# A change to a kernel

A Trainium2 kernel in raw Bass. Each change is traced through the code before it is run; then its result is given, and at the end why.

## The inputs

From the reference program:

~~~python
D_MODEL = 1024
BATCH = 1
SEQ = 512
DEPTH = 4
DEC_BATCH = 8
DEC_SEQ = 8
PAST_LEN = 1024
PAGE_SIZE = 128
N_MIXERS = 3
N_GMLP_LAYERS = (DEPTH + 2) // 3
N_CONV_LAYERS = (DEPTH + 1) // 3
N_MLA_LAYERS = DEPTH // 3
ALPHA = (2.0 * DEPTH) ** 0.25
BETA = (8.0 * DEPTH) ** -0.25
LN_EPS = 1e-5
RMS_EPS = 1e-6
GMLP_DIM = 2 * D_MODEL
GMLP_GROUPS = 8
GMLP_CHUNK = 128
CONV_WIDTH = 31
MLA_HEADS = 8
MLA_Q_RANK = 384
MLA_KV_RANK = 256
MLA_NOPE = 128
MLA_ROPE = 64
MLA_V = 128
ROPE_THETA = 10000.0
Q_BLOCK = 128
MLA_SCALE = (MLA_NOPE + MLA_ROPE) ** -0.5
FFN_DIM = ((8 * D_MODEL + 3 * 256 - 1) // (3 * 256)) * 256
kernel_name = 'hybrid_gmlp_conformer_mla_adaln_deepnorm_step'
~~~

## The kernel

This version passes the check below. Parts that the changes do not touch are left out, as marked.

~~~python
from contextlib import ExitStack
import numpy as np
import concourse.bass as bass
from concourse import mybir
F32 = mybir.dt.float32
F32R = mybir.dt.float32r
I32 = mybir.dt.int32
ACT = mybir.ActivationFunctionType
ALU = mybir.AluOpType
AX = mybir.AxisListType
P = 128
D = 1024
KT = D // P
SEQ = 512
DEC_B, DEC_T = 8, 8
NS = DEC_B * DEC_T
TOK = SEQ + NS
HALF = TOK // 2
HP = SEQ - HALF
TT = 5
DEPTH = 4
NC = 1 + DEC_B
ADA_M = 6 * KT
FFN = 2816
GDIM = 2048
GROUPS = 8
# ... lines 27 to 39 left out
UNIT = 1024
SLOTS, BANKS = 5, 4
# ... lines 42 to 50 left out
RING_T = 4
# ... lines 52 to 57 left out
    def up(self, k=1):
        self.n += k
        return self.n
# ... lines 61 to 64 left out
def half_cols(h):
    return slice(h * HALF, (h + 1) * HALF)
def trunk(nc, A, O):
    ctx = ExitStack()
    with ctx:
        def sem(name):
            return ctx.enter_context(nc.semaphore(name))
        top = [-(-nc.sbuf_base // 64) * 64]
        def at(name, shape, dt, offset):
            return nc.alloc_sbuf_tensor_at(name, shape, dt, offset=offset)
        def size(shape):
            n = 4
            for s in shape[1:]:
                n *= s
            return -(-n // 64) * 64
        def sb(name, shape, dt=F32):
            t = at(name, shape, dt, top[0])
            top[0] += size(shape)
            return t
        def region(nbytes):
            start = top[0]
            top[0] += nbytes
            return start
        class Place:
            def __init__(self, start, nbytes, tag):
                self.at, self.end, self.tag = start, start + nbytes, tag
            def __call__(self, name, shape, dt=F32):
                t = at(name, shape, dt, self.at)
                self.at += size(shape)
                assert self.at <= self.end, (self.tag, name, self.at - self.end)
                return t
        ident = sb("ident", [P, P])
        ones = sb("ones", [P, P])
        xa = sb("xa", [P, KT, TOK])
        par = sb("par", [P, C_END])
        cs = sb("cs", [P, RING_T, KT, NC])
        cb = sb("cb", [P, RING_T, KT, NC])
        ag = sb("ag", [P, 2 * DEPTH + 1, KT])
        ab = sb("ab", [P, 2 * DEPTH + 1, KT])
        gate = sb("gate", [P, RING_T, KT, NC])
        cact = sb("cact", [P, KT, CP])
        mtmp = sb("mtmp", [P, KT, NC])
        ada_row = sb("ada_row", [P, 512])
        epsl = sb("epsl", [P, 2])
        smt = sb("smt", [P, NS])
        pt_sb = sb("pt_sb", [1, DEC_B * PAGES], I32)
        w_hi_at = top[0]
        w_hi = sb("w_hi", [P, SLOTS, UNIT], F32R)
        w_lo = sb("w_lo", [P, SLOTS, UNIT], F32R)
        w_raw = at("w_raw", [P, SLOTS, UNIT], F32, top[0] - size([P, SLOTS, UNIT]))
        HB = 2 * KT * TOK * 4
        h_at = region(HB)
        h_hi = at("h_hi", [P, KT, TOK], F32R, h_at)
        h_lo = at("h_lo", [P, KT, TOK], F32R, h_at + HB // 2)
        a_at = region(HB)
        a_hi = at("a_hi", [P, KT, TOK], F32R, a_at)
        a_lo = at("a_lo", [P, KT, TOK], F32R, a_at + HB // 2)
        LNB = 4 * TOK * 8
# ... lines 123 to 136 left out
        SB = nc.sbuf_usable_end - s_at
        HFB = 2 * 4 * HALF * 4
        hf_at = s_at + (SB - HFB) // 64 * 64
        hf = at("hf", [P, 2, 4, HALF], F32, hf_at)
        sp0 = Place(s_at, SB, "setup")
        x_in = sp0("x_in", [P, TT, D])
        stage = sp0("stage", [P, 4, P])
        sp1 = Place(s_at, SB, "gmlp")
        v_sb = sp1("v_sb", [P, TT, GDIM])
        wsT = sp1("wsT", [P, GROUPS, P])
# ... lines 147 to 155 stand in the diff
        ws_raw = ga("ws_raw", [P, GROUPS, P])
        wss_raw = ga("wss_raw", [NS, GROUPS, P])
        tril = ga("tril", [P, P])
        ada_w0 = ga("ada_w0", [P, ADA0, 2048])
        bst = ga("bst", [P, TT, GROUPS, 6])
        sp2 = Place(s_at, SB, "conv")
        full = sp2("full", [P, 2, FULL])
        yc = sp2("yc", [P, KT, TOK])
        stT = sp2("stT", [P, KT, DEC_B * CTX])
        snew = sp2("snew", [P, 2, NS])
# ... lines 166 to 224 left out
        pb = ctx.enter_context(nc.psum_tensor("pb", [P, 8, 512], F32))
# ... lines 226 to 234 left out
        acc_ready = sem("acc_ready")
        acc_free = sem("acc_free")
        aux_ready = sem("aux_ready")
        aux_free = sem("aux_free")
# ... lines 239 to 248 left out
        a_ready = sem("a_ready")
# ... lines 250 to 255 left out
        yc_ready = sem("yc_ready")
        var_ready = sem("var_ready")
        std_ready = sem("std_ready")
        sg_ready = sem("sg_ready")
        v_ready = sem("v_ready")
        ws_in = sem("ws_in")
# ... lines 262 to 267 stand in the diff
        full_ready = sem("full_ready")
        wd_ready = sem("wd_ready")
        diag_free = sem("diag_free")
        diag_ready = sem("diag_ready")
        st_ready = sem("st_ready")
        d_ready = sem("d_ready")
# ... lines 274 to 294 left out
        def one(t, m, cols=slice(None)):
            return t[:, m, cols]
        def per_row(t, e, m):
            r = t[:, e % RING_T, m, :]
            return r[:, 0:1], r[:, 1:NC].unsqueeze(2).to_broadcast([P, DEC_B, DEC_T])
        def bt(ap):
            return ap.rearrange("p (b t) -> p b t", b=DEC_B)
# ... lines 302 to 322 left out
        plan = Plan()
# ... lines 324 to 327 left out
        def plan_down_norm(w, k0, kt, by_half=False):
# ... lines 329 to 434 left out
        def _(sp):
# ... lines 436 to 445 left out
            for name in ("conv_b_pw1", "conv_b_dw", "conv_ln_g", "conv_ln_b", "conv_b_pw2", "c_prompt", "c_sample"):
                src = A[name].rearrange("l (m c) -> (l m) c", c=P)
# ... lines 448 to 451 left out
            for dst, src in loads:
                sp.dma_start(dst, src).then_inc(const_in, 16)
            U = Tally()
            def load_to(end):
                while U.n < end:
                    u = U.n
                    s = u % SLOTS
                    if u >= SLOTS:
                        sp.wait_ge(acc_ready, plan.freed[u - SLOTS])
                    at_ = 0
                    for src in plan.srcs[u]:
                        words = src.shape[1] * src.shape[2]
                        sp.dma_start(w_raw[:, s, at_:at_ + words].rearrange("p (k n) -> p k n", k=src.shape[1]), src
                                     ).then_inc(raw_full[s], 16)
                        at_ += words
                    U.up()
# ... lines 468 to 478 left out
            def ffn(l):
# ... lines 480 to 491 left out
                load_to(plan.mark[l, "end"])
            ada_to(0, KT)
            a_n = Tally()
            for l in range(DEPTH):
                j, t = l // 3, 2 * l
                if l % 3 == 0:
                    for gg in range(GROUPS):
                        load_to(plan.mark[l, "v", gg])
                        if l == 0:
                            ada_to(0, KT + sum(ADA_V[:gg]) + ADA0)
                    sp.wait_ge(h_ready, 4 * t + 4)
                    for ph in range(2):
                        for g in range(4 * ph, 4 * ph + 4):
                            load_to(plan.mark[l, ph, 2 * (g % 4)])
                            sp.wait_ge(a_ready, 8 + a_n.n - 4)
                            for n, name in enumerate(("gmlp_ln_g", "gmlp_ln_b")):
                                sp.dma_start(gbt[:, g % 2, n, :], A[name][j, g * 256:(g + 1) * 256]
                                             .partition_broadcast(P)).then_inc(gb_full[g % 2], 16)
                            sp.dma_start(bsb[:, g % 2, :], A["gmlp_b_s"][j, g:g + 1, :]
                                         .broadcast_to([P, P])).then_inc(gb_full[g % 2], 16)
                            a_n.up(4)
                elif l % 3 == 1:
                    a_n.up(16)
                else:
                    load_to(plan.mark[l, "q"])
# ... lines 517 to 535 left out
                    sp.wait_ge(nm_ready, 4 * HEADS + DEC_B // 2)
# ... lines 537 to 549 left out
            for n in range(2):
                sp.wait_ge(vo_done[n], VOUTS * 16 + 16)
            sp.wait_ge(kv_out, 64)
        @block.gpsimd
        def _(pool):
# ... lines 555 to 565 left out
            U = Tally()
# ... lines 567 to 607 left out
        def _(pe):
            pe.sem_inc(diag_free, 2)
            U, G, X, AR, PR, AT, AB = [Tally() for _ in range(7)]
            def take_units(k):
                pe.wait_ge(split_full, U.n + k)
                slots = [(U.n + n) % SLOTS for n in range(k)]
                U.up(k)
                return slots
            def mm(out, lhsT, rhs, start, stop):
                return nc.tensor.matmul(out, lhsT, rhs, start=start, stop=stop)
# ... lines 618 to 639 left out
            def acc_bank():
                pe.wait_ge(acc_free, G.n + 1)
                return G.n % BANKS
            def aux_bank():
                pe.wait_ge(aux_free, X.n + 1)
                return BANKS + X.n % BANKS
            def product(out, ks, w_at, m_hi, m_lo, w_moves=False):
                n = len(ks)
                for q, k in enumerate(ks):
                    s, cols = w_at(k)
# ... lines 650 to 655 left out
            def half_product(slot, kt, h, act, waits=None, a_waits=None):
                b = acc_bank()
                hi, lo = act
                if waits is not None or a_waits is not None:
                    for k in range(kt):
                        if k % 4 == 0 and a_waits is None:
                            pe.wait_ge(h_ready, 4 * waits + 2 * h + k // 4 + 1)
                        elif k % 4 == 0:
                            pe.wait_ge(a_ready, 8 + a_waits + 8 * h + k + 4)
                        for e, (w, a) in enumerate(((w_hi, hi), (w_hi, lo), (w_lo, hi))):
                            last = mm(pb[:, b, 0:HALF], w[:, slot, k * P:(k + 1) * P], a[:, k, half_cols(h)],
                                      k == 0 and e == 0, k == kt - 1 and e == 2)
                else:
                    last = product(pb[:, b, 0:HALF], range(kt), lambda k: (slot, slice(k * P, (k + 1) * P)),
                                   lambda k: hi[:, k, half_cols(h)], lambda k: lo[:, k, half_cols(h)])
                last.then_inc(acc_ready, 1)
                G.up()
            def transposes(parts):
                b = aux_bank()
                for n, (c0, src) in enumerate(parts):
                    rows, cols = src.shape
# ... lines 677 to 686 stand in the diff
            def two_banks(t, h):
                banks = []
                for _ in range(2):
                    banks.append(aux_bank())
                    X.up()
                stat_banks[t, h] = banks
                return [pb[:, b, 0:HALF] for b in banks]
            def second_stats():
                mean_p, sq_p = two_banks(NT.n, 1)
                cols = half_cols(1)
# ... lines 697 to 700 left out
                mm(mean_p, ones[:], part[:, 0, 1, cols], False, True).then_inc(mean_ready, 1)
                mm(sq_p, ones[:], part[:, 1, 1, cols], False, True).then_inc(aux_ready, 1)
# ... lines 703 to 706 left out
            def first_four(t, h, step, units=None):
                for part_ in range(2):
                    pe.wait_ge(h_ready, 4 * t + 2 * h + part_ + 1)
                    for i in range(4):
                        if part_ == 0:
                            if units is not None and i % 2 == 0:
                                units(i // 2)
                            pe.wait_ge(acc_free, G.n + i + 1)
                        for k in range(4 * part_, 4 * part_ + 4):
                            last = step(i, k, (G.n + i) % BANKS)
                        if part_:
                            last.then_inc(acc_ready, 1)
# ... lines 719 to 741 left out
            def conv_stats(h):
                mean_p, sq_p = two_banks("conv", h)
                cols = half_cols(h)
# ... lines 745 to 751 left out
            def down_norm(kt, turn=False, by_half=False):
                slots = []
                for m in range(4):
                    slots += take_units(1)
                    if by_half:
                        half_product(slots[m], kt, 0, (a_hi, a_lo), a_waits=AR.n - 16)
                        continue
                    for h in range(2):
                        pe.wait_ge(a_ready, 8 + AR.n - 1 + h)
                        half_product(slots[m], kt, h, (a_hi, a_lo))
                    if turn and m == 1:
                        ada_turn()
                if by_half:
                    for s in slots:
                        half_product(s, kt, 1, (a_hi, a_lo), a_waits=AR.n - 16)
                slots = []
                for m in range(4):
                    slots += take_units(1)
                    half_product(slots[m], kt, 0, (a_hi, a_lo))
                mean_p, sq_p = two_banks(NT.n, 0)
                cols = half_cols(0)
                pe.wait_ge(part_ready, PT.n + 1)
                mm(mean_p, ones[:], part[:, 0, 0, cols], True, False)
                mm(sq_p, ones[:], part[:, 1, 0, cols], True, False)
                b = acc_bank()
                for k in range(kt):
                    for e, (w, a) in enumerate(((w_hi, a_hi), (w_hi, a_lo), (w_lo, a_hi))):
                        last = mm(pb[:, b, 0:HALF], w[:, slots[0], k * P:(k + 1) * P], a[:, k, half_cols(1)],
                                  k == 0 and e == 0, k == kt - 1 and e == 2)
                    if k == kt // 2 - 1:
                        pe.wait_ge(part_ready, PT.n + 3)
                        mm(mean_p, ones[:], part[:, 0, 1, cols], False, False)
                        pe.wait_ge(y_ready, YR.n + 4)
                        mm(mean_p, ones[:], xa[:, 7, cols], False, True).then_inc(mean_ready, 1)
                        mm(sq_p, ones[:], part[:, 1, 1, cols], False, False)
                        pe.wait_ge(sq_ready, SQ.n + 4)
                        mm(sq_p, ones[:], sq[:, 7, cols], False, True).then_inc(aux_ready, 1)
                last.then_inc(acc_ready, 1)
                G.up()
                for m in range(1, 4):
                    half_product(slots[m], kt, 1, (a_hi, a_lo))
            def gate_up(first, count, wait_h, fresh, more):
# ... lines 794 to 798 left out
                for m in range(2 * fresh, count):
                    s_a, s_b = take_units(2)
                    for h in range(2):
                        for s in (s_a, s_b):
                            half_product(s, KT, h, (h_hi, h_lo))
# ... lines 804 to 806 left out
            for n, rows in enumerate((P, DEPTH * ADA_M - P, P, C_END - C_PW1)):
                transposes([(0, stage[0:rows, n, :])])
            for tt in range(TT):
                rows = P if tt < 4 else NS
                for q in range(2):
                    transposes([(i * P, x_in[0:rows, tt, (4 * q + i) * P:(4 * q + i + 1) * P]) for i in range(4)])
# ... lines 813 to 818 stand in the diff
                for h in range(2):
                    first_tokens(t, h, slots, (256, 256))
                for n, (gg, tt) in enumerate(first_order(GROUPS)):
                    if n < 8:
                        if l == 0 and (gg, tt) == (0, TT - 1):
                            ada_pairs(ADA_V[0])
                        continue
                    if gg not in slots:
                        slots[gg] = take_units(2)
                    b = acc_bank()
                    product(pb[:, b, 0:256], range(KT),
                            lambda k: (slots[gg][k // 4], slice(k % 4 * 256, k % 4 * 256 + 256)),
                            lambda k: h_hi[:, k, token_tile(tt)], lambda k: h_lo[:, k, token_tile(tt)],
                            w_moves=True).then_inc(acc_ready, 1)
# ... lines 833 to 866 stand in the diff
                t = 2 * l
                def state_turns():
                    pe.wait_ge(st_in_full, 48)
                    transposes([(k * CW, wd_in[:, k * P:(k + 1) * P]) for k in range(KT)])
                    for k in range(KT):
                        transposes([(n * 4 * CTX, st_in[:, n, k * P:(k + 1) * P]) for n in range(2)])
# ... lines 873 to 876 left out
                for m in range(KT):
# ... lines 878 to 888 left out
                    last.then_inc(aux_ready, 1)
# ... lines 890 to 897 left out
            def tok_major(chunk, tt, kts, hi, lo):
                slots, slot_of, n = chunk
                b = acc_bank()
                product(pb[:, b, 0:n], range(kts),
                        lambda k: (slots[slot_of(k)[0]], slice(slot_of(k)[1] * n, (slot_of(k)[1] + 1) * n)),
                        lambda k: hi[:, k, token_tile(tt)], lambda k: lo[:, k, token_tile(tt)],
                        w_moves=True).then_inc(acc_ready, 1)
                G.up()
            def mla(l):
# ... lines 907 to 921 left out
                for k in range(6):
                    def src(tt):
# ... lines 924 to 1081 left out
            for tt in range(TT):
                pe.wait_ge(xa_ready, 16 * 2 * DEPTH + (8 if tt < 2 else 16))
                cols = slice(tt * P, min((tt + 1) * P, TOK))
# ... lines 1085 to 1092 left out
        def _(act):
            fn = nc.scalar.activation
            G, Q, SV, VNA, KA = Tally(), Tally(), Tally(), Tally(), Tally()
# ... lines 1096 to 1103 left out
            def down_norm():
                square(0, 4, 0)
                square(0, 4, 1)
                square(4, 7, 0)
                square(7, 8, 0)
                G.up(16)
# ... lines 1110 to 1115 left out
            def apply(t, early, loads=None):
                for h in range(2):
# ... lines 1118 to 1122 left out
                    for g in range(2):
# ... lines 1124 to 1126 left out
                        for i in range(4):
# ... lines 1128 to 1130 left out
                            for dst in (hf[:, g, i, 0:w], h_hi[:, m, h * HALF:h * HALF + w]):
                                last = fn(dst, xa[:, m, h * HALF:h * HALF + w], ACT.Identity,
                                          scale=cs[:, t % RING_T, m, 0:1], bias=cb[:, t % RING_T, m, 0:1])
# ... lines 1134 to 1140 left out
            def residuals(t):
                act.wait_ge(h_ready, 4 * (t + 1))
                for h in range(2):
                    for m in range(KT):
                        fn(xa[:, m, half_cols(h)], xa[:, m, half_cols(h)], ACT.Identity,
                           scale=ag[:, t, m:m + 1], bias=ab[:, t, m:m + 1]).then_inc(xa_ready, 1)
            def final():
                t = 2 * DEPTH
                for h in range(2):
                    deviation(t, h)
                    for m in range(KT):
                        if m % 2 == 0:
                            act.wait_ge(n_ready, 8 * t + 4 * h + m // 2 + 1)
                        fn(xa[:, m, half_cols(h)], xa[:, m, half_cols(h)], ACT.Identity,
                           scale=ag[:, t, m:m + 1], bias=ab[:, t, m:m + 1]).then_inc(xa_ready, 1)
                    if h == 0:
                        square(4, 8, 1)
            def gate(q, b, func, **kw):
                act.wait_ge(acc_free, G.n - 2 + BANKS)
                act.wait_ge(acc_ready, G.n + 1)
                fn(sg[:, q, :], pb[:, b, 0:HALF], func, **kw).then_inc(sg_ready, 1)
# ... lines 1162 to 1173 left out
            def conv_gate(m, q):
                act.wait_ge(acc_free, G.n - 2 + BANKS)
                act.wait_ge(acc_ready, G.n + 2)
                fn(sg[:, q, :], pb[:, (G.n + 1) % BANKS, 0:HALF], ACT.Sigmoid, bias=one1(par, m, C_PW1 + KT)
                   ).then_inc(sg_ready, 1)
                G.up(2)
            def gmlp_v(gg, tt):
                act.wait_ge(acc_ready, G.n + 1)
                fn(v_sb[:, tt, gg * 256:(gg + 1) * 256], pb[:, G.n % BANKS, 0:256], ACT.Gelu).then_inc(v_ready, 1)
# ... lines 1183 to 1186 left out
            def gmlp(l):
                j, ws = l // 3, A["gmlp_w_s"][l // 3]
                act.wait_ge(ws_zero, j + 1)
                act.dma_start(ws_raw[:], ws.rearrange("g t s -> t g s")).then_inc(ws_in, 16)
                act.dma_start(tril[:], A["c_tril"]).then_inc(ws_in, 16)
                for b in range(DEC_B):
                    act.dma_start(wss_raw[8 * b:8 * b + 8, :, NS + 8 * b:NS + 8 * b + 8],
                                  ws[:, 0:8, 0:8].rearrange("g t s -> t g s")).then_inc(ws_in, 16)
                for n, (gg, tt) in enumerate(first_order(GROUPS)):
                    if n == 10:
                        residuals(2 * l)
                    if n >= 4:
# ... lines 1199 to 1220 stand in the diff
                for n in range(2):
                    act.dma_start(st_in[:, n, :], st[n * 4 * CTX:(n + 1) * 4 * CTX]).then_inc(st_in_full, 16)
                act.dma_start(wd_in[:], A["conv_w_dw"][0]).then_inc(st_in_full, 16)
                act.dma_start(O["new_conv_sample"][0, :, 0:CTX - DEC_T, :],
                              A["state_conv"][0, :, DEC_T:, :]).then_inc(out_done, 16)
            def conv_first():
                for m in range(2):
                    conv_gate(m, m)
            def conv(l):
                conv_first()
                residuals(2 * l)
                for m in range(KT):
# ... lines 1233 to 1235 left out
                    fn(sqy[:, m % 2, :], yc[:, m, :], ACT.Square).then_inc(ysq_ready, 1)
# ... lines 1237 to 1240 left out
                act.dma_start(O["new_conv_prompt"][0, 0], st_p).then_inc(out_done, 16)
                act.dma_start(O["new_conv_sample"][0, :, CTX - DEC_T:, :], st_s).then_inc(out_done, 16)
                for h in range(2):
                    deviation("conv", h)
                for h in range(2):
                    for g in range(2):
                        n = 2 * h + g
                        act.wait_ge(yn_ready, n + 1)
                        if n >= 2:
                            act.wait_ge(a_ready, KA.n + 8 + 4 * (n - 1))
                        for i in range(4):
                            m = 4 * g + i
                            last = fn(hf[:, g, i, :], yc[:, m, half_cols(h)], ACT.Silu,
                                      scale=par[:, C_CG + m:C_CG + m + 1], bias=par[:, C_CB + m:C_CB + m + 1])
# ... lines 1255 to 1265 left out
            def mla(l):
# ... lines 1267 to 1306 left out
                for p in range(DEC_B // 2):
                    act.wait_ge(nm_ready, NA + p + 1)
                    for q in range(3):
                        k0, k1 = (q * 512, (q + 1) * 512) if q < 2 else (PAST, PAST + P)
                        fn(sp_[:, k0:k1], pb[:, score_banks[p][q], 0:k1 - k0], ACT.Exp, scale=SCALE,
                           bias=satt[:, 0:1], accum_out=satt[:, 1 + q:2 + q])
# ... lines 1313 to 1334 left out
        def _(dve):
            v = nc.vector
            G, X, XR, SG = Tally(), Tally(), Tally(), Tally()
            ST, SQ, GB = Tally(), Tally(), [Tally(), Tally()]
            def aux():
                dve.wait_ge(aux_ready, XR.up())
                b = BANKS + X.n % BANKS
                X.up()
                return b
            def split(hi, lo, src):
                v.tensor_copy(hi, src)
                dve.drain()
                return v.tensor_tensor(lo, src, hi.bitcast(F32), ALU.subtract)
# ... lines 1348 to 1371 left out
            AG, AC, PR = Tally(), Tally(), Tally()
# ... lines 1373 to 1422 left out
            SQ, HF = Tally(), Tally()
            def add_norm(e, m, h):
                gp, gs = per_row(gate, e, m)
                dve.wait_ge(acc_ready, G.n + 1)
                ps = pb[:, G.n % BANKS, 0:HALF]
                w = HP if h else HALF
                y = one(xa, m, slice(h * HALF, h * HALF + w))
                if h:
                    v.tensor_tensor(bt(ps[:, HP:HALF]), bt(ps[:, HP:HALF]), gs, ALU.mult)
                last_ = v.scalar_tensor_tensor(out=y, in0=ps[:, 0:w], scalar=gp, in1=y, op0=ALU.mult, op1=ALU.add)
                if h:
                    dve.drain()
                    ys = one(xa, m, slice(SEQ, TOK))
                    last_ = v.tensor_tensor(ys, ys, ps[:, HP:HALF], ALU.add)
                last_.then_inc(acc_free, 1)
                G.up()
# ... lines 1439 to 1476 left out
            def halves(h, g):
# ... lines 1478 to 1482 left out
                v.tensor_tensor(h_lo[:, ms, half_cols(h)], hf[:, g], h_hi[:, ms, half_cols(h)].bitcast(F32),
                                ALU.subtract).then_inc(h_ready, 1)
            def down_norm(e, early=None, turn=False, by_half=False):
# ... lines 1486 to 1530 left out
                for g in range(2):
                    for m0 in (4 * g, 4 * g + 2):
                        second.normalise(m0, m0 + 2)
                    if not last:
                        samples(t, g)
                        if g == 0:
                            early()
                        halves(1, g)
                SQ.up(7)
            def add_product(e, m, h):
                gp, gs = per_row(gate, e, m)
                if h:
                    dve.drain()
                dve.wait_ge(acc_ready, G.n + 1)
                ps = pb[:, G.n % BANKS, 0:HALF]
                w = HP if h else HALF
                y = one(xa, m, slice(h * HALF, h * HALF + w))
                if h:
                    v.tensor_tensor(bt(smt[:]), bt(ps[:, HP:HALF]), gs, ALU.mult)
                last_ = v.scalar_tensor_tensor(out=y, in0=ps[:, 0:w], scalar=gp, in1=y, op0=ALU.mult, op1=ALU.add)
                if h:
                    dve.drain()
                    ys = one(xa, m, slice(SEQ, TOK))
                    last_ = v.tensor_tensor(ys, ys, smt[:], ALU.add)
                last_.then_inc(acc_free, 1)
                G.up()
            def down(e):
                dve.wait_ge(xa_ready, 16 * (e + 1))
                for m in range(KT):
                    for h in range(2):
                        add_product(e, m, h)
            def gated_product(h, q):
                dve.wait_ge(acc_ready, G.n + 2)
                dve.wait_ge(sg_ready, SG.up())
                v.tensor_tensor(pr[:, q, :], pb[:, (G.n + 1) % BANKS, 0:HALF], sg[:, q, :], ALU.mult
                                ).then_inc(acc_free, 2)
                G.up(2)
            def gated_split(m, h, q):
                dve.drain()
                split(one(a_hi, m, half_cols(h)), one(a_lo, m, half_cols(h)), pr[:, q, :]).then_inc(a_ready, 1)
# ... lines 1571 to 1573 left out
            def ffn_first():
# ... lines 1575 to 1588 left out
            def gmlp_v(gg, tt):
                dve.wait_ge(v_ready, VV.up())
                v.bn_stats(bst[:, tt, gg, :], v_sb[:, tt, gg * 256:(gg + 1) * 256]).then_inc(acc_free, 1)
# ... lines 1592 to 1594 left out
                    gmlp_v(n // 2, n % 2)
            def gmlp(l):
                j = l // 3
                v.memset(wss_raw[:], 0.0).then_inc(ws_zero, 1)
                for n, (gg, tt) in enumerate(first_order(GROUPS)):
                    if n >= 4:
# ... lines 1601 to 1670 stand in the diff
                dve.wait_ge(acc_ready, G.n + 2)
                dve.wait_ge(sg_ready, SG.up())
                ps = pb[:, G.n % BANKS, 0:HALF]
                w = HALF if h == 0 else HP
                if h:
                    v.scalar_tensor_tensor(out=snew[:, m % 2, :], in0=ps[:, HP:HALF], scalar=b1,
                                           in1=sg[:, q, HP:HALF], op0=ALU.add, op1=ALU.mult)
                v.scalar_tensor_tensor(out=full[:, m % 2, CTX + h * HALF:CTX + h * HALF + w],
                                       in0=ps[:, 0:w], scalar=b1, in1=sg[:, q, 0:w],
                                       op0=ALU.add, op1=ALU.mult).then_inc(acc_free, 2)
# ... lines 1681 to 1684 left out
            def conv(l):
# ... lines 1686 to 1688 left out
                v.tensor_copy(wdT[:].rearrange("p k w -> p (k w)"), pb[:, aux(), 0:KT * CW]).then_inc(aux_free, 1)
                for m in range(KT):
                    v.tensor_copy(stT[:, m, :], pb[:, aux(), 0:DEC_B * CTX]).then_inc(aux_free, 1)
# ... lines 1692 to 1701 left out
                def taps(m):
                    yp, ys = one(yc, m, slice(0, SEQ)), bt(one(yc, m, slice(SEQ, TOK)))
# ... lines 1704 to 1715 left out
                    v.reduce_sum(ys, prods[m % 2][:], AX.X).then_inc(prod_used, 1)
                    v.scalar_tensor_tensor(out=yp, in0=pb[:, aux(), :], scalar=bd, in1=yp, op0=ALU.add, op1=ALU.add)
                    dve.drain().then_inc(aux_free, 2)
# ... lines 1719 to 1721 left out
                    for dst, n, c0 in ((st_p, CTX, 0), (st_s, NS, P)):
                        last_ = v.tensor_copy(dst[:, m * P:(m + 1) * P], pb[0:n, b, c0:c0 + P])
# ... lines 1724 to 1757 left out
            def mla(l):
# ... lines 1759 to 1790 left out
                for k in range(6):
                    for n, (cols, src) in enumerate(((slice(0, SEQ), slice(0, SEQ)), (slice(SEQ, TOK), slice(NS, P)))):
                        ps = pb[:, aux(), src]
# ... lines 1794 to 2006 left out
def kernel(**inputs):
# ... lines 2008 to 2011 left out
    feeds, A, O = {}, {}, {}
    for name, a in arrays.items():
        feeds["in_" + name] = a
        A[name] = nc.dram_tensor("in_" + name, a.shape, mybir.dt.from_np(a.dtype), kind="ExternalInput").ap()
    for name, shape in OUTS_.items():
        O[name] = nc.dram_tensor("out_" + name, shape, F32, kind="ExternalOutput").ap()
# ... lines 2018 to 2020 left out
~~~

## The check

Each version is built for the chip and then run in the instruction-level simulator with its race detector on. The run must end, and the outputs must be finite and agree with the reference within bounds. A version can fail by a data race, a semaphore race, a deadlock, NaN or inf, wrong values, a read of memory that it has not written, or a refusal by the build. The simulator fills memory that was never written with NaN and refuses most reads of bytes that still belong to an earlier tile.

## Change 1, to the kernel above

~~~diff
--- before.py
+++ after.py
@@ -147,9 +147,10 @@
         wssT = sp1("wssT", [P, GROUPS, NS])
         bag = sp1("bag", [P, TT, 2])
         vrs = sp1("vrs", [P, TT])
+        vnb = sp1("vnb", [P, TT])
+        u_sb = at("u_sb", [P, 2, TOK], F32, hf_at)
         gl = Place(ln_at, LNB, "gmlp-ln")
         vn = gl("vn", [P, 2, TT, 256])
-        u_sb = gl("u_sb", [P, TOK])
         gbt = gl("gbt", [P, 2, 2, 256])
         bsb = gl("bsb", [P, 2, P])
         ga = Place(a_at, HB, "gmlp-act")
@@ -262,6 +263,8 @@
         ws_zero = sem("ws_zero")
         ws_ready = sem("ws_ready")
         gb_full = [sem(f"gb_full{i}") for i in range(2)]
+        vr_ready = sem("vr_ready")
+        vh_ready = sem("vh_ready")
         vn_ready = sem("vn_ready")
         vo_done = [sem(f"vo_done{i}") for i in range(2)]
         st_in_full = sem("st_in_full")
@@ -677,10 +680,21 @@
                     last = nc.tensor.transpose(pb[0:cols, b, c0:c0 + rows], src, ident[0:rows, 0:rows])
                 last.then_inc(aux_ready, 1)
                 X.up()
-            def down(kt):
+            def down(kt, late=0):
                 for m in range(KT):
                     (s,) = take_units(1)
                     for h in range(2):
+                        if m == 0 and h == 0 and late:
+                            b = acc_bank()
+                            for k in range(kt):
+                                if k in (0, kt - late):
+                                    pe.wait_ge(a_ready, 8 + AR.n - 2 * (late if k == 0 else 0))
+                                for e, (w, a) in enumerate(((w_hi, a_hi), (w_hi, a_lo), (w_lo, a_hi))):
+                                    last = mm(pb[:, b, 0:HALF], w[:, s, k * P:(k + 1) * P], a[:, k, 0:HALF],
+                                              k == 0 and e == 0, k == kt - 1 and e == 2)
+                            last.then_inc(acc_ready, 1)
+                            G.up()
+                            continue
                         pe.wait_ge(a_ready, 8 + AR.n - 1 + h)
                         half_product(s, kt, h, (a_hi, a_lo))
             PT, YR, SQ, NT = Tally(), Tally(), Tally(), Tally(1)
@@ -813,6 +827,11 @@
             pe.wait_ge(act_c, 1)
             ada_pairs(KT)
             ada_turn()
+            def spatial_turns(l):
+                pe.wait_ge(ws_ready, l // 3 + 1)
+                for q in range(2):
+                    transposes([(i * P, ws_raw[:, 4 * q + i, :]) for i in range(4)])
+                transposes([(g * NS, wss_raw[:, g, :]) for g in range(GROUPS)])
             def gmlp(l):
                 t = 2 * l
                 slots = {}
@@ -833,34 +852,37 @@
                     G.up()
                     if l == 0 and tt == TT - 1:
                         ada_pairs(ADA_V[gg])
-                pe.wait_ge(ws_ready, l // 3 + 1)
-                for q in range(2):
-                    transposes([(i * P, ws_raw[:, 4 * q + i, :]) for i in range(4)])
-                transposes([(g * NS, wss_raw[:, g, :]) for g in range(GROUPS)])
+                    if (gg, tt) == (3, TT - 1):
+                        spatial_turns(l)
                 if l == 0:
                     ada_turn()
+                def gated_u(i):
+                    (s,) = take_units(1)
+                    for h in range(2):
+                        half_product(s, KT, h, (h_hi, h_lo))
+                def spatial(i):
+                    g, mt = divmod(i, 2)
+                    pe.wait_ge(vn_ready, VN.n + g + 1)
+                    b = aux_bank()
+                    for tt in range(4):
+                        last = mm(pb[:, b, tt * P:(tt + 1) * P], vn[:, g % 2, tt, mt * P:(mt + 1) * P],
+                                  one(wsT, g), True, True)
+                    last.then_inc(aux_ready, 1)
+                    X.up()
+                    b = aux_bank()
+                    mm(pb[:, b, 0:NS], vn[:, g % 2, 4, mt * P:(mt + 1) * P], one(wssT, g),
+                       True, True).then_inc(aux_ready, 1)
+                    X.up()
                 for ph in range(2):
-                    for g in range(4 * ph, 4 * ph + 4):
-                        gg = g % 2
-                        VN.up()
-                        for mt in range(2):
-                            (s,) = take_units(1)
-                            for h in range(2):
-                                half_product(s, KT, h, (h_hi, h_lo))
-                            pe.wait_ge(vn_ready, VN.n)
-                            b = aux_bank()
-                            for tt in range(4):
-                                last = mm(pb[:, b, tt * P:(tt + 1) * P], vn[:, gg, tt, mt * P:(mt + 1) * P],
-                                          one(wsT, g), True, True)
-                            last.then_inc(aux_ready, 1)
-                            X.up()
-                            b = aux_bank()
-                            mm(pb[:, b, 0:NS], vn[:, gg, 4, mt * P:(mt + 1) * P], one(wssT, g),
-                               True, True).then_inc(aux_ready, 1)
-                            X.up()
+                    gated_u(8 * ph)
+                    for i in range(8 * ph, 8 * ph + 8):
+                        if i % 8 < 7:
+                            gated_u(i + 1)
+                        spatial(i)
                     AR.up(16)
                     if ph == 0:
-                        down(KT)
+                        down(KT, late=2)
+                VN.up(GROUPS)
                 down_norm(KT)
             VN = Tally()
             def conv(l):
@@ -1199,22 +1221,38 @@
                         gmlp_v(gg, tt)
                 act.wait_ge(var_ready, SV.up())
                 fn(vrs[:], bag[:, :, 1], ACT.Sqrt, bias=epsl[:, 0:1]).then_inc(std_ready, 1)
-                for ph in range(2):
-                    for g in range(4 * ph, 4 * ph + 4):
-                        gg = g % 2
-                        act.wait_ge(vn_ready, VNA.up())
-                        act.dma_start(O["new_gmlp_v_sample"][l // 3].rearrange("b t c -> (b t) c")
-                                      [:, g * 256:(g + 1) * 256], vn[NS:P, gg, 4, :]).then_inc(vo_done[gg], 16)
-                        for mt in range(2):
-                            for h in range(2):
-                                act.wait_ge(acc_ready, G.n + 1)
-                                act.wait_ge(a_ready, KA.n + 7)
-                                fn(u_sb[:, half_cols(h)], pb[:, G.n % BANKS, 0:HALF], ACT.Gelu
-                                   ).then_inc(sg_ready, 1)
-                                G.up()
-                                KA.up()
-                    if ph == 0:
+                def normalise_v(g):
+                    if g == 0:
+                        act.wait_ge(vr_ready, j + 1)
+                    act.wait_ge(vo_done[g % 2], 16 + 16 * (VNA.n + g) // 2 - 8 * (g % 2))
+                    if g >= 2:
+                        act.wait_ge(a_ready, 8 + KA.n + 4 * (g - 1))
+                    for tt in range(TT):
+                        last = fn(vn[:, g % 2, tt, :], v_sb[:, tt, g * 256:(g + 1) * 256], ACT.Identity,
+                                  scale=vrs[:, tt:tt + 1], bias=vnb[:, tt:tt + 1])
+                    last.then_inc(vh_ready, 1)
+                normalise_v(0)
+                for g in range(GROUPS):
+                    for i in (2 * g, 2 * g + 1):
+                        for h in range(2):
+                            act.wait_ge(acc_ready, G.n + 1)
+                            act.wait_ge(acc_free, BANKS + G.n)
+                            if i >= 2 and h == 0:
+                                act.wait_ge(a_ready, 8 + KA.n + 2 * (i - 1))
+                            fn(u_sb[:, i % 2, half_cols(h)], pb[:, G.n % BANKS, 0:HALF], ACT.Gelu
+                               ).then_inc(sg_ready, 1)
+                            G.up()
+                        act.drain().then_inc(acc_free, 2)
+                        if i % 2 == 0:
+                            act.wait_ge(vn_ready, VNA.n + g + 1)
+                            act.dma_start(O["new_gmlp_v_sample"][j].rearrange("b t c -> (b t) c")
+                                          [:, g * 256:(g + 1) * 256], vn[NS:P, g % 2, 4, :]).then_inc(vo_done[g % 2], 16)
+                    if g + 1 < GROUPS:
+                        normalise_v(g + 1)
+                    if g == 3:
                         G.up(16)
+                VNA.up(GROUPS)
+                KA.up(32)
                 down_norm()
             def conv_loads():
                 st = A["state_conv"][0].rearrange("b r d -> (b r) d")
@@ -1601,70 +1639,73 @@
                         gmlp_v(gg, tt)
                     if l == 0 and tt == TT - 1:
                         ada_pairs(0, ADA_V[gg])
+                    if (gg, tt) == (2, TT - 1):
+                        dve.wait_ge(ws_in, 160 * (j + 1))
+                        v.tensor_tensor(ws_raw[:], ws_raw[:], tril[:].unsqueeze(1).to_broadcast([P, GROUPS, P]),
+                                        ALU.mult)
+                        v.tensor_tensor(wss_raw[:, :, NS:], wss_raw[:, :, NS:],
+                                        tril[0:NS, 0:NS].unsqueeze(1).to_broadcast([NS, GROUPS, NS]), ALU.mult)
+                        dve.drain().then_inc(ws_ready, 1)
+                    if (gg, tt) == (4, 0):
+                        for q in range(2):
+                            v.tensor_copy(wsT[:, 4 * q:4 * q + 4, :].rearrange("p g t -> p (g t)"), pb[:, aux(), :]
+                                          ).then_inc(aux_free, 1)
+                        v.tensor_copy(wssT[:].rearrange("p g t -> p (g t)"), pb[:, aux(), :]).then_inc(aux_free, 1)
                 dve.drain()
                 for tt in range(TT):
                     v.bn_aggr(bag[:, tt, :], bst[:, tt].rearrange("p g s -> p (g s)"))
                 dve.drain().then_inc(var_ready, 1)
-                dve.wait_ge(ws_in, 160 * (j + 1))
-                v.tensor_tensor(ws_raw[:], ws_raw[:], tril[:].unsqueeze(1).to_broadcast([P, GROUPS, P]), ALU.mult)
-                v.tensor_tensor(wss_raw[:, :, NS:], wss_raw[:, :, NS:],
-                                tril[0:NS, 0:NS].unsqueeze(1).to_broadcast([NS, GROUPS, NS]), ALU.mult)
-                dve.drain().then_inc(ws_ready, 1)
                 dve.wait_ge(std_ready, ST.up())
                 v.reciprocal(vrs[:], vrs[:])
                 dve.drain()
-                for q in range(2):
-                    v.tensor_copy(wsT[:, 4 * q:4 * q + 4, :].rearrange("p g t -> p (g t)"), pb[:, aux(), :]
-                                  ).then_inc(aux_free, 1)
-                v.tensor_copy(wssT[:].rearrange("p g t -> p (g t)"), pb[:, aux(), :]).then_inc(aux_free, 1)
+                v.scalar_tensor_tensor(out=vnb[:], in0=bag[:, :, 0], scalar=-1.0, in1=vrs[:], op0=ALU.mult, op1=ALU.mult)
+                dve.drain().then_inc(vr_ready, 1)
                 if l == 0:
                     ada_coefs(0, 2)
-                for ph in range(2):
-                    for i in range(2):
-                        for gg in range(2):
-                            g = i * 2 + (4 * ph + gg)
-                            dve.wait_ge(gb_full[gg], GB[gg].up(48))
-                            dve.wait_ge(vo_done[gg], VO.n + 16)
-                            for tt in range(TT):
-                                v.tensor_scalar(vn[:, gg, tt, :], v_sb[:, tt, g * 256:(g + 1) * 256],
-                                                bag[:, tt, 0:1], vrs[:, tt:tt + 1], ALU.subtract, ALU.mult)
-                            for n, op in enumerate((ALU.mult, ALU.add)):
-                                dve.drain()
-                                last_ = v.tensor_tensor(vn[:, gg], vn[:, gg],
-                                                        gbt[:, gg, n, :].unsqueeze(1).to_broadcast([P, TT, 256]), op)
-                            last_.then_inc(vn_ready, 1)
-                            for mt in range(2):
-                                m = i * 4 + (2 * gg + mt)
-                                bp, bs_ = aux(), aux()
-                                dve.wait_ge(aux_ready, XR.n)
-                                pp = pb[:, bp, :].rearrange("p (c t) -> p c t", c=4)
-                                v.tensor_tensor(pp, pp, bsb[:, gg, :].unsqueeze(1).to_broadcast([P, 4, P]), ALU.add)
-                                ps = bt(pb[:, bs_, 0:NS])
-                                v.tensor_tensor(ps, ps, bsb[:, gg, 0:DEC_T].unsqueeze(1)
-                                                .to_broadcast([P, DEC_B, DEC_T]), ALU.add)
-                                dve.drain()
-                                for h in range(2):
-                                    dve.wait_ge(sg_ready, SG.up())
-                                    if h == 0:
-                                        v.tensor_tensor(u_sb[:, 0:HALF], u_sb[:, 0:HALF], pb[:, bp, 0:HALF], ALU.mult)
-                                    else:
-                                        v.tensor_tensor(u_sb[:, HALF:SEQ], u_sb[:, HALF:SEQ], pb[:, bp, HALF:SEQ],
-                                                        ALU.mult).then_inc(aux_free, 1)
-                                        v.tensor_tensor(u_sb[:, SEQ:], u_sb[:, SEQ:], pb[:, bs_, 0:NS], ALU.mult
-                                                        ).then_inc(aux_free, 1)
-                                    dve.drain().then_inc(acc_free, 1)
-                                    split(one(a_hi, m, half_cols(h)), one(a_lo, m, half_cols(h)), u_sb[:, half_cols(h)]
-                                          ).then_inc(a_ready, 1)
-                                    G.up()
-                            if gg:
-                                VO.up(16)
-                    if ph:
-                        for n in range(2):
-                            dve.wait_ge(vo_done[n], VO.n + 16)
-                    if ph:
-                        down_norm(2 * l, ffn_first)
-                    else:
+                def gains(g):
+                    gg = g % 2
+                    dve.wait_ge(gb_full[gg], GB[gg].up(48))
+                    dve.wait_ge(vh_ready, VO.n + g + 1)
+                    for n, op in enumerate((ALU.mult, ALU.add)):
+                        last_ = v.tensor_tensor(vn[:, gg], vn[:, gg],
+                                                gbt[:, gg, n, :].unsqueeze(1).to_broadcast([P, TT, 256]), op)
+                        dve.drain()
+                    dve.sem_inc(vn_ready, 1)
+                def gated_tile(i):
+                    g = i // 2
+                    m, q, bias = i % 8, i % 2, bsb[:, g % 2, :]
+                    bp, bs_ = aux(), aux()
+                    dve.wait_ge(aux_ready, XR.n)
+                    pp, ps = pb[:, bp, :], pb[:, bs_, 0:NS]
+                    v.tensor_tensor(pp.rearrange("p (c t) -> p c t", c=4), pp.rearrange("p (c t) -> p c t", c=4),
+                                    bias.unsqueeze(1).to_broadcast([P, 4, P]), ALU.add)
+                    v.tensor_tensor(bt(ps), bt(ps), bias[:, 0:DEC_T].unsqueeze(1).to_broadcast([P, DEC_B, DEC_T]),
+                                    ALU.add)
+                    dve.drain()
+                    dve.wait_ge(sg_ready, SG.up(2))
+                    parts = ((slice(0, SEQ), pp), (slice(SEQ, TOK), ps))
+                    for cols, src in parts:
+                        v.tensor_tensor(src, u_sb[:, q, cols], src, ALU.mult)
+                    dve.drain()
+                    for cols, src in parts:
+                        v.tensor_copy(a_hi[:, m, cols], src)
+                    dve.drain()
+                    for cols, src in parts:
+                        last_ = v.tensor_tensor(a_lo[:, m, cols], src, a_hi[:, m, cols].bitcast(F32), ALU.subtract)
+                    dve.drain().then_inc(a_ready, 2)
+                    dve.sem_inc(aux_free, 2)
+                    G.up(2)
+                gains(0)
+                for i in range(16):
+                    gated_tile(i)
+                    if i % 2 == 0 and i < 14:
+                        gains(i // 2 + 1)
+                    if i == 7:
                         down(2 * l)
+                VO.up(GROUPS)
+                for n in range(2):
+                    dve.wait_ge(vo_done[n], 16 + 8 * VO.n)
+                down_norm(2 * l, ffn_first)
             VV, VO = Tally(), Tally()
             def gated_in(m, h, q):
                 b1 = one1(par, m, C_PW1)
~~~

### Trace

1. The hunks in order.
 - Placement: adds `vnb` (20 bytes, padded to 64). `u_sb` becomes `[P, 2, TOK]` at `hf_at` and leaves the `gl` region.
 - Semaphores: adds `vr_ready` and `vh_ready`.
 - PE `down`: gains `late`, which splits the first `a_ready` wait.
 - PE `spatial_turns`: moves to follow (3, TT-1). The gmlp loop is now `gated_u(i+1)` ahead of `spatial(i)`.
 - ACT: now computes `vn` from `v_sb`, `vrs` and `vnb`, writes `u_sb`, and increments `acc_free`.
 - DVE: masks and copies `ws` earlier. `gains` and `gated_tile` replace the old body, DVE no longer increments `acc_free` in gmlp tiles, and `a_ready` rises by 2 per tile.

2. Operand legality. `vn` by ACT is `Identity` with `scale=vrs[:, tt:tt+1]` and `bias=vnb[:, tt:tt+1]`, both `[P,1]` in SBUF. `vnb` = -mean*rstd gives (v - mean)*rstd. It is written after the `dve.drain()` behind `reciprocal`, and a further drain carries `vr_ready`. ACT waits `vr_ready, j + 1`. The DVE product `v.tensor_tensor(src, u_sb[...], src, ALU.mult)` has one PSUM input and an fp32 PSUM output, which is legal. Closed.

3. `spatial_turns`. DVE raises `ws_ready` after (2, 4), PE transposes after (3, 4), and DVE evacuates at (4, 0) in three `aux()` takes. PE adds three `aux_ready` for them. For l = 0, `ada_pairs` sits in between on both sides in the order of gg, and its body is left out. No cycle shows in the printed lines.

4. `vn` slots. For g=0 the wait is 16 + 0 - 0 = 16; for g=1 it is 16 + 8//1 with the precedence `16 * 1 // 2` = 8, minus 8, so 16. For g=2 it is 16 + 16 = 32, after one output of slot 0. For g=7 it is 16 + 56 - 8 = 64, after three outputs of slot 1. The end wait on DVE is 16 + 8*8 = 80, after four per slot. PE reads of `vn` for g-2 are covered by `a_ready, 8 + KA.n + 4 * (g - 1)`: g=2 needs 4, both tiles of g=0. Closed.

5. `gbt` and `bsb`. SP loads g once `a_ready` reaches 8 + 4g - 4, so tiles of g-2 are finished (2 tiles x 2 x (g-1) = 4g-4). DVE waits `gb_full` for g in `gains(g)`. For g=1, `gains(1)` runs after tile 0 and SP needs only 8 + 0. Closed.

6. `u_sb` at `hf_at`. Is the area free? `hf` is 2*4*288*4 = 9216 bytes and the new `u_sb` is 4608, so it fits inside `hf`. But `sp1` may reach there: `v_sb` 40960 + `wsT` 4096 + `wssT` 2048 + three times 64 = 47296 bytes from `s_at`. The printed allocations alone before `s_at` (`xa` 18432, weights 40960, `h` and `a` 73728, the LN area 18432, small tensors) come to roughly 160 KB. With about 208 KiB usable, `hf_at` would fall inside `wsT`. ACT would then overwrite matrices that `spatial` still reads. The build's usable size and lines 123 to 136 are not visible, so this stays a possible fault.

7. How `acc_free` counts. PE takes a bank after `pe.wait_ge(acc_free, G.n + 1)` and uses `G.n % BANKS` with BANKS = 4. Product G may reuse its bank only once G - 3 products are freed, so the semaphore equals 4 + products freed: an initial credit of BANKS. The unchanged `gate` and `conv_gate` agree: `act.wait_ge(acc_free, G.n - 2 + BANKS)` means G.n - 2 products freed. The line that gives the credit is left out, but fewer would idle a bank and more would let PE overwrite an unread one.

8. Is ACT's `G` the same count? `act.wait_ge(acc_ready, G.n + 1)` needs exactly the next PE product, and `half_product` gives one `acc_ready` per `G.up()`. So ACT's `G.n` is the number of products before this one.

9. The first tile by hand, with G0 products before it. PE issues `gated_u(0)` as products G0 and G0+1, then `gated_u(1)` as G0+2 and G0+3. At i=0, h=0, ACT waits `acc_ready >= G0 + 1`, then `act.wait_ge(acc_free, BANKS + G.n)` = 4 + G0. That is met once every earlier v product has been freed by DVE's `gmlp_v`. The Gelu runs, then `G.up()`.

10. At i=0, h=1, ACT's `G.n` is G0 + 1. `acc_ready >= G0 + 2` is met. Then `acc_free` must reach 4 + G0 + 1, so product G0 must have been freed. Who frees it? The only increment for these products is `act.drain().then_inc(acc_free, 2)`, which stands after the `for h` loop on the same queue, behind this wait. The old `dve.drain().then_inc(acc_free, 1)` was removed. `gated_tile` increments only `a_ready` and `aux_free`, and calls `G.up(2)` without an `acc_free` increment.

11. Could another increment fill the gap? DVE's stream there is `gains(0)`, then `gated_tile(0)`, which waits `sg_ready, SG.up(2)`. ACT has given one of the two, and the second comes after the blocked wait. DVE's later freeing, in `down` after i=7, is out of reach. For l = 0, `ada_coefs(0, 2)` comes earlier, and any accumulator product it frees is already part of the count in G0. PE can issue G0+2 and G0+3, then `spatial(0)` and `spatial(1)`. Its `gated_u(2)` comes between those and needs `acc_free >= G0 + 5`, which is missing as well. ACT, DVE and PE all stop.

12. The rest. `down(KT, late=2)` waits first for 8 + AR.n - 4, then 8 + AR.n, with 16 increments per phase from eight tiles, so the counts match. `u_sb` reuse waits `8 + KA.n + 2 * (i - 1)`, tile i-2 finished. `a_ready` carries a drain. These close, but lie past the stop.

13. Weighing. The self-wait at i=0, h=1 is met on every schedule in layer 0: ACT asks for a credit that it alone gives, two instructions later. The overlap of `u_sb` with `wsT` rests on sizes not fully printed. If real, a race could be reported from the first Gelu against PE's spatial reads, but it is less certain. The forecast is a deadlock in the first gmlp layer.

Verdict before the run: it deadlocks (chance of passing: 5 in 100).

### Result

The version failed with a data race.

~~~text
RaceCondition: Single-core race (core 0)
READ(wsT_86) without proper synchronization with prior op WRITE(u_sb_91) which is Activation instruction #106, but this READ is only synchronized with Activation instructions through #105.
Prior Instruction I-28108 : ACT Activation wait:S[acc_free]>=44 out=[dt.float32@u_sb_91_set:[[1152, 128], [1, 288]]] in=[dt.float32@pb_set:[[4096, 128], [1, 288]], 0, 1, 0] func=ActivationFunctionType.Gelu  update:S[sg_ready]++1
Current Instruction I-5569 :  PE Matmult wait:S[aux_free]>=24 out=[dt.float32@pb_set+3584:[[4096, 128], [1, 128]]] in=[dt.float32@wsT_86_set:[[1024, 128], [1, 128]], dt.float32@vn_92_set:[[2560, 128], [1, 128]]] start_tensor_calc=True stop_tensor_calc=True tile_size=(128, 128) tile_position=(0, 0) 
~~~

## Trying a fix

Step 6 found it: I-28108 (`acc_free` 44, ACT #106) writes `u_sb_91` over `wsT_86`, read by I-5569 (`aux_free` 24); ACT ordering reaches #105. `u_sb` needs free bytes. Step 10's stop was hidden. Tile 15's ACT increment also needs ordering before `down_norm`'s.

~~~diff
--- before.py
+++ after.py
@@ -149,8 +149,8 @@
         vrs = sp1("vrs", [P, TT])
         vnb = sp1("vnb", [P, TT])
-        u_sb = at("u_sb", [P, 2, TOK], F32, hf_at)
         gl = Place(ln_at, LNB, "gmlp-ln")
         vn = gl("vn", [P, 2, TT, 256])
-        gbt = gl("gbt", [P, 2, 2, 256])
+        u_sb = gl("u_sb", [P, 2, TOK])
+        gbt = v_sb[:, 0:4, 0:256].rearrange("p (s n) c -> p s n c", s=2)
         bsb = gl("bsb", [P, 2, P])
         ga = Place(a_at, HB, "gmlp-act")
@@ -508,4 +508,5 @@
                             load_to(plan.mark[l, ph, 2 * (g % 4)])
                             sp.wait_ge(a_ready, 8 + a_n.n - 4)
+                            sp.wait_ge(vh_ready, GROUPS * j + 1)
                             for n, name in enumerate(("gmlp_ln_g", "gmlp_ln_b")):
                                 sp.dma_start(gbt[:, g % 2, n, :], A[name][j, g * 256:(g + 1) * 256]
@@ -1237,5 +1238,6 @@
                         for h in range(2):
                             act.wait_ge(acc_ready, G.n + 1)
-                            act.wait_ge(acc_free, BANKS + G.n)
+                            if h == 0:
+                                act.wait_ge(acc_free, BANKS + G.n)
                             if i >= 2 and h == 0:
                                 act.wait_ge(a_ready, 8 + KA.n + 2 * (i - 1))
@@ -1704,4 +1706,5 @@
                         down(2 * l)
                 VO.up(GROUPS)
+                dve.wait_ge(acc_free, BANKS + G.n)
                 for n in range(2):
                     dve.wait_ge(vo_done[n], 16 + 8 * VO.n)
~~~

The `gl` area holds `vn`, two `u_sb` buffers and `bsb`: 15872 of 18432 bytes. `gbt` takes group 0's columns of `v_sb`, dead after `normalise_v(0)`; SP waits for `vh_ready` 1, then 9. ACT asks for `acc_free` only at h=0, so no tile awaits its own credit. DVE's new wait orders tile 15's increment before `down_norm`. Risks are the strided `gbt` view and unprinted users of the area. Passing is somewhat more likely than not. Chance of passing: 66 in 100.

The patched version deadlocked.

~~~text
DeadlockException: Deadlock detected!
simulate(): machine quiescent with 18 timeline(s) still parked — deadlock:
  Core 0: PE waits for DVE, DVE waits for SP, SP waits for PE.
  Core 0: PE is stuck at I-5974 (Matmult, kernel.py:621): a_ready (Sem133) is 22 and must be >= 24. DVE I-30449 (Drain, just before kernel.py:1590) would add 2, but comes 17 instructions after I-30428, where DVE is stuck; 220 more instructions would add to it.
  Core 0: DVE is stuck at I-30428 (EventSemaphore, just before kernel.py:1672): gb_full0 (Sem148) is 96 and must be >= 144. SP I-296 (DMACopy, kernel.py:512) would add 16, but comes 4 instructions after I-289, where SP is stuck; 17 more instructions would add to it.
  Core 0: SP is stuck at I-289 (DM
~~~

### A second try, on top of the first

The first race is gone and another fault that it hid now shows. After tiles 0 to 6, `a_ready` is 8 + 14 = 22. PE, in `down(KT, late=2)`, needs 24, tile 7's. DVE gives that only after `gains(4)`, which the change put behind tile 6; it waits for `gb_full0` 144, the third 48. SP sends group 4's rows only behind `load_to(plan.mark[l, 1, 0])`. SP waits for PE; the text is cut at I-289, likely a weight load there whose slot `down` must free. So `gains(4)` must follow `down`. Step 5 looked only at `gains(1)`. The delay removes the `vh_ready` order between tile 7's `acc_free` increment and those of `down`, so DVE needs an explicit wait there too. Moving SP's loads instead would rest on unprinted marks.

~~~diff
--- before.py
+++ after.py
@@ -1701,8 +1701,10 @@
                 for i in range(16):
                     gated_tile(i)
-                    if i % 2 == 0 and i < 14:
+                    if i % 2 == 0 and i not in (6, 14):
                         gains(i // 2 + 1)
                     if i == 7:
+                        dve.wait_ge(acc_free, BANKS + G.n)
                         down(2 * l)
+                        gains(4)
                 VO.up(GROUPS)
                 dve.wait_ge(acc_free, BANKS + G.n)
~~~

Tile 7 now needs only group 3, so `a_ready` reaches 24, PE runs `down` and SP can reach group 4. PE's `spatial(8)` waits for `vn_ready` 5, raised after `down`; ACT's output of group 4 waits for the same count. The new `acc_free` wait needs only ACT's drain for tile 7, which waits for nothing in `down`. What remains is the second phase, layer 3 and the handover to `down_norm`, not yet reached by a run. Chance of passing: 70 in 100.

The patched version passed the check.

The pass shows that the version as patched completes the second phase and layer 3 with no race found over shared bytes, although `gbt` now shares bytes with `v_sb` by design; it was not run on a chip. The other users of the `gl` area are not printed, so that `u_sb` does not collide with them rests on the run alone. The patch cures. It gives up two early starts: group 0's gain rows, and all that SP queues behind them, wait for `normalise_v(0)`, and `gains(4)` waits for `down`. No run tested DVE's two `acc_free` waits or the h=0 guard alone. That I-289 is a weight load whose slot `down` frees remains a guess.

## Why change 1 failed

Before the change, `u_sb` had bytes of its own in `gl`, so no order against `wsT` was needed. Live tensors must not share bytes; ordering alone would not help, since the Gelu destroys matrices still to be read. A chip would meet this fault too: the Trainium skill calls unsynchronised access to the same memory a real hazard. The second fault's rule: an engine must not wait for a load queued behind work that needs its own later increment.

The trace in hindsight. Step 6 had the first cause, and step 13 even named "the first Gelu against PE's spatial reads", but ranked it second as "less certain". The sum was left at "roughly 160 KB". The printed tensors before `s_at` and the LN area, which is placed there as in step 6 because `ln_at` is not printed, without `par` and `cact` and with only 64 bytes counted for `pt_sb` (its `PAGES` is not printed), already take 159424 bytes. With the 208 KiB that step 6 assumes, 212992 bytes, at most 53568 are left, so `hf_at` is at most 44352 bytes past `s_at`, below the end of `wsT` at 45056.

The order also decided it: the stop in step 10 does not prevent the race. PE needs no more of ACT than `normalise_v(0)` to reach `spatial(0)`, and by then the first Gelu may run. Step 11 lists `spatial(1)` as issuable, yet `gated_u(2)` stands before it and needs `acc_free` 45.

The self-wait of steps 9 and 10 is consistent with the code but was not run to its stop; the patched version guards that wait with `if h == 0:`.

Step 5 closed `gbt` after following `gains(1)`, and step 12 closed `down(KT, late=2)` by its counts alone. The turn of phase, where `gains(4)` stood before tile 7, was not traced through SP's loads, and it deadlocked.

To carry over. When a tensor moves to a fixed offset inside a shared area, add up in bytes the other tensors that live there. If a deadlock is also found, check which conflicting accesses the engines still reach before they stop. Where work is moved ahead, follow its loads across each phase boundary, not only through the first group.
